# A change to a kernel

A Trainium2 kernel in Tile. Each change is traced through the code before it is run; then its result is given, and at the end why.

## The inputs

From the reference program:

~~~python
D_MODEL = 1024
BATCH = 1
SEQ = 256
DEPTH = 1
GLA_HEADS = 4
GLA_DK = 64
GLA_DV = 128
GLA_LOWRANK = 16
GLA_TAU = 16.0
GLA_CHUNK = 64
MOBA_HEADS = 8
MOBA_DH = 64
MOBA_BLOCK = 256
MOBA_TOPK = 3
MOBA_QCHUNK = 128
REL_BUCKETS = 32
REL_MAX_DIST = 128
MEM_LEN = 256
MEM_HEADS = 4
MEM_DH = 128
N_GROUPS = 4
EXPERTS_PER_GROUP = 8
N_EXPERTS = N_GROUPS * EXPERTS_PER_GROUP
TOPK_IN_GROUP = 2
D_EXPERT = 512
MOE_BLOCK = 128
EPS = 1e-6
GLA_QK = GLA_HEADS * GLA_DK
GLA_V = GLA_HEADS * GLA_DV
MOBA_W = MOBA_HEADS * MOBA_DH
MEM_W = MEM_HEADS * MEM_DH
IN_SPLITS = (GLA_QK, GLA_QK, GLA_V, GLA_V, GLA_LOWRANK, MOBA_W, MOBA_W, MOBA_W, D_MODEL, D_MODEL)
D_IN = sum(IN_SPLITS)
SPLIT_POINTS = tuple(sum(IN_SPLITS[:i + 1]) for i in range(len(IN_SPLITS) - 1))
DEPTH_2 = 2
DIFF_HEADS = 4
DIFF_HEAD_DIM = 64
DIFF_WIDTH = DIFF_HEADS * 2 * DIFF_HEAD_DIM
SB_HEADS = 8
SB_HEAD_DIM = 64
SB_WIDTH = SB_HEADS * SB_HEAD_DIM
IN_COLS = 3 * DIFF_WIDTH + 3 * SB_WIDTH + 2 * D_MODEL
def setup_inputs(seed=0):
    out = dict(first_inputs(seed))
    for name, value in second_inputs(seed + 1).items():
        if name != "x":
            out[name + "_2"] = value
    return out
def setup_inputs(seed=0):
    import zlib
    import numpy as np
    out = dict(_drawn_inputs(seed))
    spreads = {}
    factors = {'g_mem': 4.167,
     'g_cross': 3.888,
     'b_gate_2': 8.0,
     'diff_subln_2': 4.814,
     'norm_ffn_2': 3.074,
     'norm_final_2': 8.043,
     'g_moe': 3.242,
     'b_router_group': 8.0,
     'b_router_expert': 3.523}
    for name, (base, spread) in spreads.items():
        noise = np.random.default_rng([zlib.crc32(name.encode()), seed]).standard_normal(out[name].shape)
        drawn = base * np.exp(spread * noise) if base else spread * noise
        out[name] = __import__('jax').numpy.asarray(drawn.astype(out[name].dtype))
    for name, factor in factors.items():
        out[name] = (out[name] * factor).astype(out[name].dtype)
    return out
~~~

## The kernel

This version passes the check below. Parts that the changes do not touch are left out, as marked.

~~~python
import collections
import functools
import itertools
import math
from contextlib import ExitStack
import numpy as np
import concourse.bass as bass
import concourse.tile as tile
from concourse import mybir
from concourse._compat import with_exitstack
F32 = mybir.dt.float32
F32R = mybir.dt.float32r
I32 = mybir.dt.int32
AF = mybir.ActivationFunctionType
ALU = mybir.AluOpType
AX = mybir.AxisListType
P = 128
T = 256
NT = T // P
D = 1024
KD = D // P
KC = 2
RAW = 4
MOE_RAW = 15
LAG = 3
PAST = 12
E0_DOWN = 44
E0_FIRST = 3
OVER = 11
NATIVE = (3, 8, 13)
NATIVE_FROM = 3
NATIVE_TO = 13
NATIVE_END = ()
EPS = 1e-6
NEG = -1e30
BUCKET_FROM = [16, 19, 21, 24, 27, 31, 35, 40, 46, 52, 59, 67, 77, 87, 99, 113]
def _bucket(d):
    return d if d < 16 else 16 + sum(d >= b for b in BUCKET_FROM) - 1
def make_consts():
    i = np.arange(P)
    s, c = i[:, None], i[None, :]
    f = np.float32
    cols = {}
    cols["ident"] = (s == c).astype(f)
    cols["tri16"] = ((s <= c) & (s // 64 == c // 64)).astype(f) / f(16.0)
    cols["nlincl"] = -(s >= c).astype(f)
    cols["nones"] = -np.ones((P, P), f)
    cols["ones"] = np.ones((P, P), f)
    cols["before"] = (s < c).astype(f)
    cols["kltq"] = (s < c).astype(f)
    cneg = np.where(c <= s, 0.0, NEG).astype(f)
    cols["cneg"] = np.concatenate([np.zeros((P, P), f), cneg, cneg], 1)
    e, r = np.arange(64)[None, :] // 32, np.arange(64)[None, :] % 32
    cols["comb"] = ((s // 64 == e) & (s % 32 == r)).astype(f)
    cols["slots"] = np.broadcast_to(np.arange(32, dtype=f) - f(1000), (P, 32))
    cols["index"] = i.astype(f)[:, None]
    cols["down_from"] = np.broadcast_to(64 - np.arange(32, dtype=f), (P, 32))
    cols["order"] = np.broadcast_to(np.arange(32, dtype=f), (P, 32))
    oh = np.zeros((P, 384), f)
    for j in range(384):
        if j <= 255:
            oh[_bucket(255 - j), j] = 1.0
        else:
            oh[32, j] = NEG
    cols["bucket"] = oh
    inv = (10000.0 ** (-np.arange(0, 64, 2) / 64.0)).astype(f)
    ang = (np.arange(T, dtype=f)[:, None] * inv[None, :]).astype(f)
    cs, sn = np.cos(ang).astype(f), np.sin(ang).astype(f)
    cc = np.concatenate([cs, cs], 1)
    ss = np.concatenate([-sn, sn], 1)
    cols["cos"] = cc.reshape(NT, P, 64).transpose(1, 0, 2).reshape(P, NT * 64)
    cols["sin"] = ss.reshape(NT, P, 64).transpose(1, 0, 2).reshape(P, NT * 64)
    where, at = {}, 0
    for k in sum(GROUPS, ()):
        where[k] = (at, cols[k].shape[1])
        at += cols[k].shape[1]
    table = np.ascontiguousarray(np.concatenate([cols[k] for k in where], 1).astype(f))
    return table, where
GROUPS = (("ident", "ones", "before", "comb", "slots", "index", "down_from", "order"), ("tri16", "bucket"),
          ("cos", "sin", "cneg", "kltq", "nlincl", "nones"))
CONSTS, WHERE = make_consts()
@with_exitstack
def forward(ctx: ExitStack, tc: tile.TileContext, a: dict, out: bass.AP, dbg=None, upto=99):
    nc = tc.nc
    mm = nc.tensor.matmul
    const = ctx.enter_context(tc.tile_pool(name="const", bufs=1))
    big = ctx.enter_context(tc.tile_pool(name="big", bufs=1))
    wraw = ctx.enter_context(tc.tile_pool(name="wraw", bufs=RAW))
    whi = ctx.enter_context(tc.tile_pool(name="whi", bufs=4))
    wlo = ctx.enter_context(tc.tile_pool(name="wlo", bufs=4))
    tmp = ctx.enter_context(tc.tile_pool(name="tmp", bufs=2))
    gbp = ctx.enter_context(tc.tile_pool(name="gbp", bufs=1))
    sml = ctx.enter_context(tc.tile_pool(name="sml", bufs=3))
    psm = ctx.enter_context(tc.tile_pool(name="psm", bufs=4, space=bass.MemoryType.PSUM))
    pst = ctx.enter_context(tc.tile_pool(name="pst", bufs=2, space=bass.MemoryType.PSUM))
    psa = ctx.enter_context(tc.tile_pool(name="psa", bufs=2, space=bass.MemoryType.PSUM))
    dram = ctx.enter_context(tc.tile_pool(name="dram", bufs=1, space=bass.MemoryType.DRAM))
    def new(pool, shape, dt=F32, name="t", **kw):
        return pool.tile(shape, dt, name=name, tag=name, **kw)
    def bcast_rows(ap, n=P):
        return bass.AP(tensor=ap.tensor, offset=ap.offset, ap=[[0, n]] + [list(x) for x in ap.ap])
    x = new(big, [P, NT, D], name="x")
    ctab = {}
    def constants(pool, names, eng):
        first, end = WHERE[names[0]][0], sum(WHERE[names[-1]])
        v = new(pool, [P, end - first], name="c_" + names[0])
        eng.dma_start(out=v, in_=a["consts"][:, first:end])
        for k in names:
            ctab[k] = v[:, WHERE[k][0] - first:sum(WHERE[k]) - first]
    constants(const, GROUPS[0][:1], nc.scalar)
    for t in range(NT):
        nc.sync.dma_start(out=x[:, t], in_=a["x"][0, t * P:(t + 1) * P, :])
    cst = ctab.get
    ident = cst("ident")
    mhalf = new(const, [P, 8], name="mhalf")
    nc.vector.memset(mhalf, -0.5)
    def rstd_of(ss, n, dim, name):
        v = new(sml, [P, 8], name="v_" + name)
        nc.vector.tensor_scalar(v[:, :n], ss, 1.0 / dim, EPS, op0=ALU.mult, op1=ALU.add)
        r = new(sml, [P, 8], name="r_" + name)
        nc.gpsimd.tensor_tensor(r[:, :n], v[:, :n], mhalf[:, :n], op=ALU.pow)
        return r
    def gain(ap, pool=gbp, eng=nc.sync):
        g = new(pool, [P, D], name="gain")
        eng.dma_start(out=g, in_=bcast_rows(ap))
        return g
    def split(pool, shape, name):
        return new(pool, shape, F32R, name=name + "h"), new(pool, shape, F32R, name=name + "l")
    def free(ins):
        return ins
    def transpose_split(src, hi, lo, t, nk, scale=None, order=free):
        ps = new(pst, [P, 4, P], name="tp")
        for k in range(nk):
            order(nc.tensor.transpose(ps[:, k, :], src[:, k * P:(k + 1) * P], ident))
        h, l = hi[:, :, t * P:(t + 1) * P], lo[:, :, t * P:(t + 1) * P]
        if scale is None:
            order(nc.scalar.activation(h, ps[:, :nk], AF.Copy))
            order(nc.vector.tensor_sub(l, ps[:, :nk], h.bitcast(F32)))
        else:
            nc.scalar.activation(h, ps[:, :nk], AF.Copy, scale=scale)
            nc.vector.scalar_tensor_tensor(l, ps[:, :nk], scale, h.bitcast(F32), op0=ALU.mult, op1=ALU.subtract)
    def new_h(pool=big, pre="h"):
        return [split(pool, [P, 4, T], pre + n) for n in "AB"]
    def slices(*halves):
        return [(h[0][:, k], h[1][:, k]) for h in halves for k in range(h[0].shape[1])]
    class Norm:
        def __init__(self, g, pool=big, pre="h"):
            self.g, self.h = g, new_h(pool, pre)
            self.ss = new(sml, [P, 2, NT], name="ss" + pre)
        def feed(self, src, t, half, order=free):
            hs = slice(half * 512, half * 512 + 512)
            xg = new(tmp, [P, 512], name="xg")
            order(nc.vector.tensor_mul(xg, src, self.g[:, hs]))
            transpose_split(xg, *self.h[half], t, 4, order=order)
            sq = new(tmp, [P, 512], name="sq", bufs=1)
            order(nc.scalar.activation(sq, src, AF.Square, accum_out=self.ss[:, half, t:t + 1]))
        def done(self):
            s2 = new(sml, [P, NT], name="s2")
            nc.vector.tensor_add(s2, self.ss[:, 0], self.ss[:, 1])
            self.r = rstd_of(s2, NT, D, "n")
            self.xs = slices(*self.h)
            return self
        def scale(self, t):
            return self.r[:, t:t + 1]
    def norm_rows(src, g, out):
        ss = new(sml, [P, 1], name="ss")
        nc.scalar.activation(out, src, AF.Square, accum_out=ss)
        r = rstd_of(ss, 1, D, "n")
        nc.vector.scalar_tensor_tensor(out, src, r[:, 0:1], g, op0=ALU.mult, op1=ALU.mult)
    def scaled(dst, src, r, eng):
        if eng == "s":
            nc.scalar.activation(dst, src, AF.Copy, scale=r)
        else:
            nc.vector.tensor_scalar(dst, src, r, None, op0=ALU.mult)
    def keep(ins):
        return tc.keep_in_program_order(ins)
    def chunk(pool, tag, kc, n, dt=F32):
        v = new(pool, [P, KC, 512], dt, name=tag, **({"bufs": 2} if tag == "Y" else {}))
        return v if n == 512 else v.rearrange("p k n -> p (k n)")[:, 0:kc * n].rearrange("p (k n) -> p k n", n=n)
    def load(parts, kc, n, pool=wraw, tag="raw"):
        raw = chunk(pool, tag, kc, n)
        at = 0
        for src in parts:
            w = src.shape[1]
            nc.sync.dma_start(out=raw[:, :kc, at:at + w], in_=src.rearrange("(k p) n -> p k n", p=P))
            at += w
        return raw
    def high(raw, kc, n, order=free):
        h = chunk(whi, "wh", kc, n, F32R)
        order(nc.scalar.activation(h[:, :kc], raw[:, :kc], AF.Copy))
        return h
    def low(raw, h, kc, n, order=free):
        l = chunk(wlo, "wl", kc, n, F32R)
        order(nc.vector.tensor_sub(l[:, :kc], raw[:, :kc], h[:, :kc].bitcast(F32)))
        return l
    def halves(raw, kc, n, *order):
        h = high(raw, kc, n, *order)
        return h, low(raw, h, kc, n, *order)
    def wload(parts, kc, n):
        return halves(load(parts, kc, n), kc, n)
    def dense(xs, parts, n, evac, tail=1):
        nk = len(xs)
        ps = [new(psm, [P, 512], name="mm") for _ in range(NT)]
        step = KC if n == 512 else nk
        chunks = [(k0, min(step, nk - k0)) for k0 in range(0, nk, step)]
        def go(t, k0, kc, wh, wl):
            for i, (part, ww) in enumerate(((0, wh), (1, wh), (0, wl))):
                for k in range(kc):
                    mm(ps[t][:, :n], xs[k0 + k][part][:, t * P:(t + 1) * P], ww[:, k, :n],
                       start=(k0 == 0 and i == 0 and k == 0), stop=(k0 + kc == nk and i == 2 and k == kc - 1))
        held = []
# ... lines 212 to 222 left out
    def add_to_x(xs, W, then=None):
        for half in range(2):
            hs = slice(half * 512, (half + 1) * 512)
            def evac(t, ps):
                nc.vector.tensor_add(x[:, t, hs], x[:, t, hs], ps)
                if then:
                    then(x[:, t, hs], t, half)
            dense(xs, [W[:, hs]], 512, evac, tail=3 if half else 1)
    def dump(name, ap):
        if dbg is not None and name in dbg:
            nc.sync.dma_start(out=dbg[name], in_=ap)
    gmix = gain(a["g_mix"][0], eng=nc.gpsimd)
    nc.scalar.preload_act_table_set("natural_log_exp_and_others")
    n1 = Norm(gmix)
    for t in range(NT):
        for half in range(2):
# ... lines 239 to 242 left out
    mp = mix.enter_context(tc.tile_pool(name="mixp", bufs=1))
# ... lines 244 to 283 left out
    def evac(t, pp):
        qk = new(tmp, [P, 512], name="rows")
        scaled(qk, pp, n1.scale(t), "s")
        ps = new(pst, [P, 4, P], name="tp")
        for k in range(4):
            nc.tensor.transpose(ps[:, k, :], qk[:, k * P:(k + 1) * P], ident)
        ts = slice(t * P, (t + 1) * P)
        nc.vector.scalar_tensor_tensor(qe[:, :, ts], ps[:, 0:2], 0.125, qe[:, :, ts], op0=ALU.mult, op1=ALU.mult)
        nc.vector.tensor_mul(ke[:, :, ts], ke[:, :, ts], ps[:, 2:4])
        nc.vector.scalar_tensor_tensor(qi[:, :, ts], ps[:, 0:2], 0.125, qi[:, :, ts], op0=ALU.mult, op1=ALU.mult)
        nc.vector.tensor_mul(kd[:, :, ts], kd[:, :, ts], ps[:, 2:4])
# ... lines 295 to 304 left out
    bdram = dram.tile([8, 384], F32, name="bdram")
    nc.gpsimd.dma_start(out=bdram, in_=brow)
    rdram = dram.tile([P, 8 * 384], F32, name="rdram")
# ... lines 308 to 333 left out
    def rows_into(dst, nrm):
        return lambda t, ps: scaled(dst[:, t], ps, nrm.scale(t), "sv"[t])
# ... lines 336 to 356 left out
    def rows_T(dst, nrm, scale=1.0):
        def evac(t, pp):
            qm = new(tmp, [P, 512], name="rows")
            scaled(qm, pp, nrm.scale(t), "vs"[t])
            ps = new(pst, [P, 4, P], name="tp")
            for k in range(4):
                nc.tensor.transpose(ps[:, k, :], qm[:, k * P:(k + 1) * P], ident)
            nc.scalar.activation(dst[:, :, t * P:(t + 1) * P], ps, AF.Copy, scale=scale)
        return evac
# ... lines 366 to 388 left out
    for t in range(NT):
        nc.sync.dma_start(out=mem[:, t], in_=a["mem"][0, t * P:(t + 1) * P, :])
    nmem = Norm(gain(a["g_mem"]), mp, "m")
    for half in range(2):
        for t in range(NT):
            nmem.feed(mem[:, t, half * 512:half * 512 + 512], t, half)
    nmem.done()
    def softmax_scores(h, ps, qT, kT, rows, j):
        mm(ps[:, 0:256], qT[rows, j, P:2 * P], kT[rows, j, 0:256], start=True, stop=True)
        mm(ps[:, 256:384], qT[rows, j, 0:P], kT[rows, j, 0:P], start=True, stop=True)
# ... lines 399 to 409 left out
    def transpose_probs(p, pool):
        ps = new(pst, [P, 512], name="tp")
        for b in range(3):
            nc.tensor.transpose(ps[:, b * P:(b + 1) * P], p[:, b * P:(b + 1) * P], ident)
        pT = new(pool, [P, 3, P], name="pT", bufs=2)
        nc.any.tensor_copy(pT, ps[:, 0:384].rearrange("p (b q) -> p b q", b=3))
        return pT
# ... lines 417 to 426 left out
    for t in range(NT):
# ... lines 428 to 430 left out
        transpose_split(om, *omT, t, 4)
    kTc = new(big, [P, 4, T], name="kTc")
    vc = new(big, [P, NT, 512], name="vc")
    w_ckv = a["w_ckv"][0]
    dense(nmem.xs, [w_ckv[:, 0:512]], 512, rows_T(kTc, nmem))
    dense(nmem.xs, [w_ckv[:, 512:1024]], 512, rows_into(vc, nmem))
    rg = new(mp, [P, NT, 512], name="rg")
    dense(n1.xs, [w_in[:, 1024:1536]], 512, rows_into(rg, n1))
    zg = new(mp, [P, 2, NT, D], name="zg")
    def gates(nrm, zg, W, base, bias=None):
        for i in range(4):
            def evac(t, ps):
                dst = zg[:, i // 2, t, (i % 2) * 512:(i % 2) * 512 + 512]
                if bias is None:
                    scaled(dst, ps, nrm.scale(t), "s")
                else:
                    nc.vector.scalar_tensor_tensor(dst, ps, nrm.scale(t), bias[:, i * 512:(i + 1) * 512], op0=ALU.mult, op1=ALU.add)
            dense(nrm.xs, [W[:, base + 512 * i:base + 512 * (i + 1)]], 512, evac)
    def gate_tanh(zg):
        for i in range(2):
            nc.scalar.activation(zg[:, i], zg[:, i], AF.Tanh, scale=0.5)
    def merge(pool, zg, o1, o2, names, W1, W2, Wout, then):
        for half in range(2):
            hs = slice(half * 512, (half + 1) * 512)
            def evac(t, ps):
                nc.vector.scalar_tensor_tensor(zg[:, 0, t, hs], zg[:, 0, t, hs], 1.0, ps, op0=ALU.add, op1=ALU.mult)
            dense(slices(o1), [W1[:, hs]], 512, evac)
        halves = []
        for half in range(2):
# ... lines 460 to 462 left out
            def evac(t, ps):
                nc.vector.scalar_tensor_tensor(zg[:, 1, t, hs], zg[:, 1, t, hs], 1.0, ps, op0=ALU.add, op1=ALU.mult)
                nc.vector.tensor_add(zg[:, 0, t, hs], zg[:, 0, t, hs], zg[:, 1, t, hs])
                transpose_split(zg[:, 0, t, hs], *m, t, 4, scale=0.5)
            dense(slices(o2), [W2[:, hs]], 512, evac, tail=2 if half else 1)
        add_to_x(slices(*halves), Wout, then)
    gates(n1, zg, w_in, 3088)
    ogT = split(mp, [P, 4, T], "mA")
    for t in range(NT):
        th = new(mp, [P, 512], name="th", bufs=2)
        nc.scalar.activation(th, rg[:, t], AF.Tanh, scale=0.5)
        nc.vector.scalar_tensor_tensor(th, th, 1.0, rg[:, t], op0=ALU.add, op1=ALU.mult)
        nc.vector.tensor_mul(th, th, gglab)
        nc.vector.tensor_mul(og[:, t], og[:, t], th)
        transpose_split(og[:, t], *ogT, t, 4, scale=0.5)
    gate_tanh(zg)
    n2 = Norm(gain(a["g_cross"][0]))
    merge(mp, zg, ogT, omT, ("mA", "mB"), a["w_proj_gla"][0], a["w_proj_moba"][0], a["w_out"][0], n2.feed)
    n2.done()
    mix.close()
    rawstack = ExitStack()
    rowp = rawstack.enter_context(tc.tile_pool(name="rowp", bufs=1, reuse_waits="tile"))
    moeraw = rawstack.enter_context(tc.tile_pool(name="moeraw", bufs=MOE_RAW, reuse_waits="tile"))
    def finish():
        for t in range(NT):
            nc.sync.dma_start(out=out[0, t * P:(t + 1) * P, :], in_=x[:, t])
    if upto <= 1:
        return finish()
    with tc.tile_pool(name="crossp", bufs=1, reuse_waits="tile") as cp:
        qTc = new(cp, [P, 4, T], name="qTc")
        dense(n2.xs, [a["w_cq"][0]], 512, rows_T(qTc, n2, 128.0 ** -0.5), tail=2)
        oT = split(cp, [P, 4, T], "ocT")
        pm = []
        for h in range(4):
            ps = new(psm, [P, NT, T], name="mm")
            for t in range(NT):
                mm(ps[:, t], qTc[:, h, t * P:(t + 1) * P], kTc[:, h], start=True, stop=True)
            nm = new(sml, [P, NT], name="nm")
            nc.vector.tensor_reduce(nm, ps, axis=AX.X, op=ALU.max, negate=True)
            p = new(cp, [P, NT, T], name="pc", bufs=4)
            sm = new(sml, [P, NT], name="sm")
            for t in range(NT):
                nc.scalar.activation(p[:, t], ps[:, t], AF.Exp, bias=nm[:, t:t + 1], accum_out=sm[:, t:t + 1])
            rc = new(sml, [P, NT], name="rc")
            nc.vector.reciprocal(rc, sm)
            for t in range(NT):
                nc.vector.tensor_scalar(p[:, t], p[:, t], rc[:, t:t + 1], None, op0=ALU.mult)
            pm.append(p)
        for h in range(4):
            p = pm[h]
            pt = new(pst, [P, NT, T], name="tp")
            for b in range(2):
                for t in range(NT):
                    nc.tensor.transpose(pt[:, b, t * P:(t + 1) * P], p[:, t, b * P:(b + 1) * P], ident)
            pT = new(cp, [P, NT, T], name="pTc", bufs=2)
            nc.any.tensor_copy(pT, pt)
            po = new(psa, [P, 512], name="at")
            for b in range(2):
                mm(po[:, 0:T], vc[:, b, h * P:(h + 1) * P], pT[:, b], start=(b == 0), stop=(b == 1))
            nc.scalar.activation(oT[0][:, h], po[:, 0:T], AF.Copy)
            nc.vector.tensor_sub(oT[1][:, h], po[:, 0:T], oT[0][:, h].bitcast(F32))
        gmoe = gain(a["g_moe"][0])
        xgm = new(cp, [P, NT, D], name="xgm")
        ssm = new(sml, [P, 2, NT], name="ssm")
        hTf = [new(big, [P, 4, T], F32R, name=n).bitcast(F32) for n in ("hAh", "hBh")]
        pl = []
        def logits(t, half):
            for k in range(4 * half, 4 * half + 4):
                keep(mm(pl[t][:, 0:36], hTf[half][:, k % 4, t * P:(t + 1) * P], wr[:, k], start=(k == 0), stop=(k == KD - 1)))
        def feed_moe(src, t, half):
            hs = slice(half * 512, half * 512 + 512)
            if half and t == 0:
                pl.extend(new(psm, [P, 512], name="mm") for _ in range(NT))
                for i in range(NT):
                    logits(i, 0)
            nc.vector.tensor_mul(xgm[:, t, hs], src, gmoe[:, hs])
            ps = new(pst, [P, 4, P], name="tp")
            for k in range(4):
                keep(nc.tensor.transpose(ps[:, k, :], xgm[:, t, half * 512 + k * P:half * 512 + (k + 1) * P], ident))
            sq = new(tmp, [P, 512], name="sq", bufs=1)
            nc.scalar.activation(sq, src, AF.Square, accum_out=ssm[:, half, t:t + 1])
            nc.scalar.copy(hTf[half][:, :, t * P:(t + 1) * P], ps)
            if half and t:
                logits(0, 1)
        xr = new(rowp, [P, NT, D], name="xr")
        wr = new(rowp, [P, KD, 36], name="wr")
        nc.gpsimd.dma_start(out=wr[:, :, 0:4], in_=a["w_router_group"][0].rearrange("(k p) n -> p k n", p=P))
        nc.gpsimd.dma_start(out=wr[:, :, 4:36], in_=a["w_router_expert"][0].rearrange("(k p) n -> p k n", p=P))
        rb = new(rowp, [P, 36], name="rb")
        nc.gpsimd.dma_start(out=rb[:, 0:4], in_=bcast_rows(a["b_router_group"][0]))
        nc.gpsimd.dma_start(out=rb[:, 4:36], in_=bcast_rows(a["b_router_expert"][0]))
        add_to_x(slices(oT), a["w_co"][0], feed_moe)
        ss = new(sml, [P, NT], name="s2")
        nc.vector.tensor_add(ss, ssm[:, 0], ssm[:, 1])
        rm = rstd_of(ss, NT, D, "m")
        logits(1, 1)
        lg = new(rowp, [P, NT, 36], name="lg")
        for t in range(NT):
            nc.vector.scalar_tensor_tensor(lg[:, t], pl[t][:, 0:36], rm[:, t:t + 1], rb, op0=ALU.mult, op1=ALU.add)
        for t in range(NT):
            keep(nc.scalar.activation(xr[:, t], xgm[:, t], AF.Copy, scale=rm[:, t:t + 1]))
    if upto <= 2:
        return finish()
    moe = ExitStack()
    mp = moe.enter_context(tc.tile_pool(name="moep", bufs=1, reuse_waits="tile"))
    mp2 = moe.enter_context(tc.tile_pool(name="moep2", bufs=1, reuse_waits="tile"))
    shared = [(big, "hAl"), (big, "hAh"), (big, "hBh")] + [(wraw, "raw")] * RAW
    free = [(moeraw, "raw")] * MOE_RAW + [(big, n) for n in ("kTc", "vc", "hBl")] + [(gbp, "gain")]
    raws = itertools.chain(shared[3:] + free + shared[:1], [(mp, "Y")] * 2, shared[3:] + free + shared[:1], itertools.cycle(shared[3:] + free + shared[:3]))
    closing = []
    def nextraw():
        return next(v for v in raws if not closing or v[0] not in (big, gbp) or v[1] in ("kTc", "vc"))
    wg, wu, wd = a["w_exp_gate"][0], a["w_exp_up"][0], a["w_exp_down"][0]
    def product(lhs, W, nk):
        acc = [new(psa, [P, 512], name="at") for _ in range(NT)]
        for k0 in range(0, nk, KC):
            raw = load([W[k0 * P:(k0 + KC) * P, :]], KC, 512, *nextraw())
            for t in range(NT):
                for k in range(KC):
                    keep(mm(acc[t], lhs(k0 + k, t), raw[:, k], start=(k0 + k == 0), stop=(k0 + k == nk - 1)))
                yield
        return acc
    e0 = []
    def expert0():
        def rows(k, t):
            return hTf[k // 4][:, k % 4, t * P:(t + 1) * P]
        acc = yield from product(rows, wg[0], KD)
        yield
        h0 = new(mp, [P, NT, 512], name="Y", bufs=2)
        for t in range(NT):
            keep(nc.scalar.activation(h0[:, t], acc[t], AF.Sigmoid, scale=rm[:, t:t + 1]))
            keep(nc.vector.scalar_tensor_tensor(h0[:, t], acc[t], rm[:, t:t + 1], h0[:, t], op0=ALU.mult, op1=ALU.mult))
        acc = yield from product(rows, wu[0], KD)
        yield
        for t in range(NT):
            keep(nc.vector.scalar_tensor_tensor(h0[:, t], acc[t], rm[:, t:t + 1], h0[:, t], op0=ALU.mult, op1=ALU.mult))
        yield
        hT0 = new(mp, [P, 4, T], name="Y", bufs=2)
        for t in range(NT):
            ps = new(pst, [P, 4, P], name="tp")
            for k in range(4):
                keep(nc.tensor.transpose(ps[:, k, :], h0[:, t, k * P:(k + 1) * P], ident))
            keep(nc.scalar.copy(hT0[:, :, t * P:(t + 1) * P], ps))
        e0.append(hT0)
    def expert0_down():
        hT0 = e0[0]
        for half in range(2):
            hs = slice(half * 512, (half + 1) * 512)
            acc = yield from product(lambda k, t: hT0[:, k, t * P:(t + 1) * P], wd[0, :, hs], 4)
            for t in range(NT):
                keep(nc.vector.scalar_tensor_tensor(x[:, t, hs], acc[t], wt[:, t, 0:1], x[:, t, hs], op0=ALU.mult, op1=ALU.add))
    side = expert0()
    for _ in range(E0_FIRST):
        next(side)
    def s3(name, n):
        return new(mp, [P, NT, n], name=name)
    def b3(v, n):
        return v.to_broadcast([P, NT, n])
    counting = new(rowp, [P, 2, P], F32R, name="counting")
    before, ones = counting[:, 0], counting[:, 1]
    nc.gpsimd.tensor_copy(before, cst("before"))
    nc.gpsimd.tensor_copy(ones, cst("ones"))
    def each(v):
        return v.rearrange("p t (g o) -> p t g o", o=1).to_broadcast([P, NT, 4, 8])
    def by_group(v):
        return v.rearrange("p t (g e) -> p t g e", g=4)
    tt, stt = nc.vector.tensor_tensor, nc.vector.scalar_tensor_tensor
    order, down_from = cst("order"), cst("down_from")
    def first_max(v, n, name, op=ALU.is_equal):
        m, at, mi, oh = s3("m" + name, 1), s3("at" + name, n), s3("mi" + name, 1), s3("oh" + name, n)
        nc.vector.tensor_reduce(m, v, axis=AX.X, op=ALU.max)
        for t in range(NT):
            stt(at[:, t], v[:, t], m[:, t], down_from[:, 0:n], op0=ALU.is_equal, op1=ALU.mult)
        nc.vector.tensor_reduce(mi, at, axis=AX.X, op=ALU.max)
        keep(tt(oh, at, b3(mi, n), op=op))
        return m, oh
    gm, others = first_max(lg[:, :, 0:4], 4, "g", ALU.not_equal)
    em = s3("em", 32)
    stt(by_group(em), each(others), NEG, by_group(lg[:, :, 4:36]), op0=ALU.mult, op1=ALU.add)
    m1, oh1 = first_max(em, 32, "a")
    em2 = s3("em2", 32)
    stt(em2, oh1, -3e38, em, op0=ALU.mult, op1=ALU.add)
    m2, oh2 = first_max(em2, 32, "b")
    am = new(mp, [P, NT, 32], F32R, name="am")
    keep(tt(am, oh1, oh2, op=ALU.add))
    pk = new(psm, [P, NT, 32], name="mm")
    keep(mm(pk[:, 0], before, am[:, 0], start=True, stop=True))
    keep(mm(pk[:, 1], before, am[:, 1], start=True, stop=False))
    keep(mm(pk[:, 1], ones, am[:, 0], start=False, stop=True))
    key = s3("key", 32)
    keep(stt(key, am.bitcast(F32), -1000.0, pk, op0=ALU.mult, op1=ALU.add))
    xs2 = [new(mp, [P, KD, 3, 2, 32], F32R, name="xs%d" % i) for i in range(2)]
    hs2 = []
    for v in xs2:
        nc.gpsimd.memset(v[:, :, 1].bitcast(F32), 0.0)
    comb = cst("comb")
    slots = cst("slots")
    sels, Yg, sT = {}, {}, {}
    UNITS = [(1 + 2 * u, 2 + 2 * u) for u in range(7)] + [(15,)] + [(2 * u, 2 * u + 1) for u in range(8, 16)]
    last = len(UNITS) - 1
    agenda, clock = collections.defaultdict(list), [0]
    def at(n, fn, *args):
        if n <= 0:
            fn(*args)
        else:
            agenda[clock[0] + n].append((fn, args))
    def tick():
        clock[0] += 1
        for fn, args in agenda.pop(clock[0], ()):
            fn(*args)
    def flush():
        while agenda:
            tick()
    def select(u):
        n = sum(len(v) for v in UNITS[u:u + 2])
        e0 = UNITS[u][0]
        sel = sels[u] = new(mp2, [P, NT, 4, 32], name="sel")
        if n < 4:
            nc.gpsimd.memset(sel[:, :, n:], 0.0)
        keep(tt(sel[:, :, 0:n], key[:, :, e0:e0 + n].rearrange("p t (e o) -> p t e o", o=1).to_broadcast([P, NT, n, 32]),
                slots[:, None, None, :].to_broadcast([P, NT, n, 32]), op=ALU.is_equal))
    def take(u, k0):
        ps = new(pst, [P, 4, 2, 2, 32], name="tp")
        for k in range(4):
            for t in range(NT):
                keep(mm(ps[:, k].rearrange("p u e r -> p (u e r)"), xr[:, t, (k0 + k) * P:(k0 + k + 1) * P],
                        sels[u][:, t].rearrange("p e r -> p (e r)"), start=(t == 0), stop=(t == NT - 1)))
        return ps
    def put(k0, ps, units=(0, 1)):
        views = [(xs2[i][:, k0:k0 + 4, 0::2], ps[:, :, i]) for i in units]
        for v, src in views:
            keep(nc.scalar.copy(v[:, :, :, 0], src))
        for v, src in views:
            keep(tt(v[:, :, :, 1], src, v[:, :, :, 0].bitcast(F32), op=ALU.subtract))
    def gather(u, first, step, lag):
        select(u)
        for i in range(2):
            at(first + step * i, lambda k0: at(lag, put, k0, take(u, k0)), 4 * i)
# ... lines 701 to 723 left out
    wodram = dram.tile([16, T], F32, name="wodram")
    iddram = dram.tile([17], I32, name="iddram")
    def past_slots():
# ... lines 727 to 754 left out
        nc.gpsimd.dma_start(out=iddram.rearrange("(o n) -> o n", o=1), in_=ids)
    def parts(xf, e, nk, last, acc, W, col):
        def go(k0, *ww):
            for w in ww:
                for k in range(KC):
                    lhs = xf[:, k0 + k, e * 64:e * 64 + P]
                    keep(mm(acc, lhs.bitcast(F32) if len(ww) == 1 else lhs, w[:, k],
                            start=(e == 0 and k0 == 0 and w is ww[0] and k == 0),
                            stop=(e == last and k0 + KC == nk and w is ww[-1] and k == KC - 1)))
        return [(W[k0 * P:(k0 + KC) * P, col:col + 512], functools.partial(go, k0)) for k0 in range(0, nk, KC)]
    ahead, ready = collections.deque(), collections.deque()
    def stream(chunks, unit, native=NATIVE):
        for i, (src, go) in enumerate(chunks):
            if ready:
                go(*ready.popleft())
            else:
                raw = ahead.popleft() if ahead else load([src], KC, 512, *nextraw())
                go(*([raw] if i in native and NATIVE_FROM <= unit <= NATIVE_TO else halves(raw, KC, 512, keep)))
            tick()
    def flat(v):
        return v.rearrange("p k a b c -> p k (a b c)")
# ... lines 776 to 787 left out
        def turn():
            for t in range(NT):
                nc.tensor.transpose(ps[:, t * P:(t + 1) * P], selw[:, t].rearrange("p e d r -> p (e d r)"), ident)
            at(LAG, read)
        def read():
            sT[u] = new(mp, [P, T], name="selT", bufs=4)
            keep(nc.scalar.copy(sT[u], ps[:, 0:T]))
        at(2, turn)
    def up_chunks(u, G=None, U=None):
        return [c for e, x_ in enumerate(UNITS[u]) for acc, W in ((G, wg), (U, wu))
                for c in parts(flat(xs2[u % 2]), e, KD, len(UNITS[u]) - 1, acc, W[x_], 0)]
    def up(u):
        G, U = new(psm, [P, 512], name="mm"), new(psm, [P, 512], name="mm")
        at(2 if u else PAST, weights, u)
        stream(up_chunks(u, G, U), u)
        gu = [new(tmp, [P, 512], name="rows") for _ in range(2)]
        ps = new(psm, [P, 2, 4, 64], name="mm")
        def read(i, v):
            keep(nc.scalar.copy(gu[i], v))
            for k in range(4):
                keep(mm(ps[:, i, k], gu[i][:, k * P:(k + 1) * P], comb, start=True, stop=True))
        def hidden():
            if u < 2:
                hs2.append(new(mp, [P, 4, 3, 2, 32], F32R, name="hs%d" % u))
                nc.gpsimd.memset(hs2[u][:, :, 1].bitcast(F32), 0.0)
            hs = hs2[u % 2]
            hid = new(mp2, [P, 4, 64], name="hid")
            keep(nc.scalar.activation(hid, ps[:, 0], AF.Sigmoid))
            keep(nc.vector.tensor_mul(hid, hid, ps[:, 0]))
            keep(nc.vector.tensor_mul(hid, hid, ps[:, 1]))
            hv = hid.rearrange("p k (e r) -> p k e r", e=2)
            keep(nc.scalar.copy(hs[:, :, 0::2, 0], hv))
            keep(tt(hs[:, :, 0::2, 1], hv, hs[:, :, 0::2, 0].bitcast(F32), op=ALU.subtract))
        at(LAG - 4, read, 0, G)
        at(LAG, read, 1, U)
        at(LAG + 2, hidden)
    def down_chunks(u, Y=(None, None)):
        return [c for e, x_ in enumerate(UNITS[u]) for half in range(2)
                for c in parts(flat(hs2[u % 2]), e, 4, len(UNITS[u]) - 1, Y[half], wd[x_], half * 512)]
    def down(u):
        Y = [new(psa, [P, 512], name="at") for _ in range(2)]
        stream(down_chunks(u, Y), u)
        Yg[u] = new(mp, [P, 2, 512], name="Y", bufs=2)
        for half in range(2):
            at(LAG - 2 + 2 * half, lambda *v: keep(nc.scalar.copy(*v)), Yg[u][:, half], Y[half])
    def scatter(units, first, step, lag):
        def piece(t, half):
            hs = slice(half * 512, (half + 1) * 512)
            ps = new(pst, [P, 512], name="tp")
            for i, u in enumerate(units):
                mm(ps, sT[u][:, t * P:(t + 1) * P], Yg[u][:, half], start=(i == 0), stop=(i == len(units) - 1))
            at(lag, read, t, half, hs, ps)
        def read(t, half, hs, ps):
            keep(nc.vector.tensor_add(x[:, t, hs], x[:, t, hs], ps))
        for half in range(2):
            for t in range(NT):
                at(first + step * (2 * half + t), piece, t, half)
    def to_all(v):
        ps = new(pst, [P, 512], name="tp")
        keep(mm(ps, cst("ones")[0:1], v[0:1], start=True, stop=True))
        at(LAG, lambda: keep(nc.scalar.copy(v, ps)))
    def overflow():
        n = nc.values_load(ids[0:1, 16:17], min_val=0, max_val=15)
        hTo = [new(big, [P, 4, T], F32R, name=v).bitcast(F32) for v in ("hAh", "hBh")]
        hh = new(big, [P, 4, T], F32R, name="hAl").bitcast(F32)
        with tc.For_i(0, n, 1) as i:
            idt = new(mp, [1, 1], I32, name="idt")
            nc.sync.dma_start(out=idt, in_=iddram[bass.ds(i, 1)].rearrange("(o n) -> o n", o=1))
            for t in range(NT):
                for half in range(2):
                    hs = slice(half * 512, half * 512 + 512)
                    ps = new(pst, [P, 4, P], name="tp")
                    for k in range(4):
                        nc.tensor.transpose(ps[:, k, :], xr[:, t, half * 512 + k * P:half * 512 + (k + 1) * P], ident)
                    nc.scalar.copy(hTo[half][:, :, t * P:(t + 1) * P], ps)
            wot = new(mp, [P, NT], name="wot")
            nc.sync.dma_start(out=wot, in_=wodram[bass.ds(i, 1)].rearrange("o (t p) -> p (o t)", p=P))
            e = nc.values_load(idt[0:1, 0:1], min_val=0, max_val=31)
            for j in range(4):
                js = slice(j * P, (j + 1) * P)
                pg_, pu_ = new(psa, [P, 512], name="at"), new(psa, [P, 512], name="at")
                for ps, W in ((pg_, wg), (pu_, wu)):
                    ww = new(wraw, [P, KD, P], name="raw")
                    nc.sync.dma_start(out=ww, in_=W[bass.ds(e, 1), :, js].rearrange("o (k p) n -> p (o k) n", p=P))
                    for k in range(KD):
                        mm(ps[:, 0:T], ww[:, k], hTo[k // 4][:, k % 4], start=(k == 0), stop=(k == KD - 1))
                sg = new(tmp, [P, 512], name="rows")
                nc.scalar.activation(sg[:, 0:T], pg_[:, 0:T], AF.Sigmoid)
                nc.vector.tensor_mul(sg[:, 0:T], sg[:, 0:T], pg_[:, 0:T])
                nc.vector.tensor_mul(hh[:, j], sg[:, 0:T], pu_[:, 0:T])
            for half in range(2):
                hsl = slice(half * 512, (half + 1) * 512)
                py = [new(psa, [P, 512], name="at") for _ in range(NT)]
                for k0 in range(0, 4, KC):
                    ww = new(wraw, [P, KC, 512], name="raw")
                    nc.sync.dma_start(out=ww, in_=wd[bass.ds(e, 1), k0 * P:(k0 + KC) * P, hsl].rearrange("o (k p) n -> p (o k) n", p=P))
                    for t in range(NT):
                        for k in range(KC):
                            mm(py[t], hh[:, k0 + k, t * P:(t + 1) * P], ww[:, k], start=(k0 + k == 0), stop=(k0 + k == 3))
                for t in range(NT):
                    stt(x[:, t, hsl], py[t], wot[:, t:t + 1], x[:, t, hsl], op0=ALU.mult, op1=ALU.add)
    def spread(side, step=1):
        if next(side, at) is not at:
            at(step, spread, side, step)
    first = [load([src], KC, 512, *nextraw()) for src, _ in up_chunks(0)[:4]]
    firsth = [high(v, KC, 512, keep) for v in first]
    select(0)
    taken = [take(0, k0) for k0 in (0, 4)]
    for i in range(2):
        ready.append((firsth[i], low(first[i], firsth[i], KC, 512, keep)))
    for i in range(2):
        put(4 * i, taken[i], (0,))
    for i in range(2, 4):
        ready.append((firsth[i], low(first[i], firsth[i], KC, 512, keep)))
    for i in range(2):
        at(2, put, 4 * i, taken[i], (1,))
    at(LAG + 1, spread, shares())
    spread(side, 2)
    at(PAST, spread, past_slots(), LAG)
    at(E0_DOWN, spread, expert0_down())
    for u in range(last + 1):
        if u == last:
            closing.append(True)
            gf, g12 = new(gbp, [P, D], name="gain"), new(mp, [P, D], name="xs0")
            nc.gpsimd.dma_start(out=gf[0:1], in_=bcast_rows(a["g_final"], 1))
            nc.gpsimd.dma_start(out=g12[0:1], in_=bcast_rows(a["norm_attn_2"][0], 1))
            nc.gpsimd.tensor_tensor(g12[0:1], g12[0:1], gf[0:1], op=ALU.mult)
            for i, (v, half) in enumerate(itertools.product((gf, g12), range(2))):
                at(4 + 2 * i, to_all, v[:, half * 512:half * 512 + 512])
        up(u)
        if u == OVER:
            for (src, _), v in zip(down_chunks(u - 1) + up_chunks(u + 1), itertools.takewhile(lambda v: v not in shared, raws)):
                ahead.append(load([src], KC, 512, *v))
            overflow()
        if u % 2 and u < last:
            gather(u + 1, 1, 2, 3)
        if u:
            down(u - 1)
            if u % 2 == 0:
                scatter([u - 2, u - 1], LAG + 2, 3, 2)
    sums = [[new(psm, [P, 512], name="mm") for _ in range(NT)] for _ in range(2)]
    Y = [new(psa, [P, 512], name="at") for _ in range(2)]
    Yg[last] = new(mp, [P, 2, 512], name="Y", bufs=2)
    n3 = Norm(g12)
    ss2 = new(sml, [P, 2, NT], name="ss2")
    def hs(half):
        return slice(half * 512, half * 512 + 512)
    def add(t, half, u):
        lhs, rhs = (ident, x[:, t, hs(half)]) if u is None else (sT[u][:, t * P:(t + 1) * P], Yg[u][:, half])
        keep(mm(sums[half][t], lhs, rhs, start=(u is None), stop=(u == last)))
    def rows_out(half):
        keep(nc.scalar.copy(Yg[last][:, half], Y[half]))
    both = [(t, half) for half in range(2) for t in range(NT)]
    for i, v in enumerate(both):
        at(1 + i, add, *v, None)
        at(5 + i, add, *v, last - 1)
    at(5, rows_out, 0)
    chunks = down_chunks(last, Y)
    stream([chunks[i] for i in (0, 1, 4, 5, 2, 3, 6, 7)], NATIVE_TO, NATIVE_END)
    rows_out(1)
    flush()
    xg, tp = {}, {}
    def feed(v):
        t, half = v
        xg[v] = new(tmp, [P, 512], name="xg")
        keep(nc.vector.tensor_mul(xg[v], sums[half][t], g12[:, hs(half)]))
    def turn(v):
        tp[v] = new(pst, [P, 4, P], name="tp")
        for k in range(4):
            keep(nc.tensor.transpose(tp[v][:, k, :], xg[v][:, k * P:(k + 1) * P], ident))
    def place(v, part):
        t, half = v
        h, l = (w[:, :, t * P:(t + 1) * P] for w in n3.h[half])
        if part == 0:
            keep(nc.scalar.activation(h, tp[v], AF.Copy))
        else:
            keep(nc.vector.tensor_sub(l, tp[v], h.bitcast(F32)))
    def store(v):
        t, half = v
        keep(nc.scalar.copy(x[:, t, hs(half)], sums[half][t]))
    a0, a1, b0, b1 = both
    for v in (a0, a1):
        add(*v, last)
        store(v)
        feed(v)
    turn(a0)
    add(*b0, last)
    place(a0, 0)
    place(a0, 1)
    turn(a1)
    add(*b1, last)
    store(b0)
    feed(b0)
    place(a1, 0)
    place(a1, 1)
    turn(b0)
    store(b1)
    feed(b1)
    place(b0, 0)
    place(b0, 1)
    turn(b1)
    place(b1, 0)
    place(b1, 1)
    for t, half in both:
        sq = new(tmp, [P, 512], name="sq", bufs=1)
        nc.scalar.activation(sq, x[:, t, hs(half)], AF.Square, accum_out=n3.ss[:, half, t:t + 1])
    n3.done()
    for t, half in both:
        v = x[:, t, hs(half)]
        nc.vector.tensor_mul(v, v, gf[:, hs(half)])
        sq = new(tmp, [P, 512], name="sq", bufs=1)
        nc.scalar.activation(sq, v, AF.Square, accum_out=ss2[:, half, t:t + 1])
    s2 = new(sml, [P, NT], name="s2")
    nc.vector.tensor_add(s2, ss2[:, 0], ss2[:, 1])
    nc.vector.tensor_mul(s2, s2, n3.r[:, 0:NT])
    nc.vector.tensor_mul(s2, s2, n3.r[:, 0:NT])
    r2 = rstd_of(s2, NT, D, "f")
    for t in range(NT):
        nc.vector.tensor_scalar(x[:, t], x[:, t], n3.scale(t), None, op0=ALU.mult)
    r12 = new(sml, [P, 8], name="r12")
    nc.vector.tensor_mul(r12[:, 0:NT], n3.r[:, 0:NT], r2[:, 0:NT])
    n3.r = r12
    moe.close()
    rawstack.close()
    if upto <= 3:
        return finish()
    const2 = ctx.enter_context(tc.tile_pool(name="const2", bufs=1, reuse_waits="tile"))
    constants(const2, GROUPS[2], nc.gpsimd)
    ct, snt = cst("cos").rearrange("p (t d) -> p t d", t=NT), cst("sin").rearrange("p (t d) -> p t d", t=NT)
    cneg, kltq, nlincl, nones = cst("cneg"), cst("kltq"), cst("nlincl"), cst("nones")
    def heads8(v):
        return v.rearrange("p (h d) -> p h d", h=8)
    def layer(l, nrm, nxt):
        lam_init = 0.8 - 0.6 * math.exp(-0.3 * l)
        W = a["w_in_2"][l]
        tc.keep_in_program_order(nc.scalar.preload_act_table_set("natural_log_exp_and_others"))
        with tc.tile_pool(name="attp%d" % l, bufs=1, reuse_waits="tile") as ap:
            lp = new(ap, [P, 4, 64], name="lp")
            nc.gpsimd.dma_start(out=lp, in_=bcast_rows(a["diff_lambda_2"][l]))
            lq = new(ap, [P, 2, 64], name="lq")
            nc.vector.tensor_mul(lq, lp[:, 0::2], lp[:, 1::2])
            nlam = new(ap, [P, 2], name="nlam")
            nc.vector.tensor_reduce(nlam, lq, axis=AX.X, op=ALU.add)
            nc.scalar.activation(nlam, nlam, AF.Exp)
            nc.vector.tensor_sub(nlam[:, 0:1], nlam[:, 1:2], nlam[:, 0:1])
            nc.vector.tensor_scalar(nlam[:, 0:1], nlam[:, 0:1], -lam_init, None, op0=ALU.add)
            sub = new(ap, [P, P], name="sub")
            nc.gpsimd.dma_start(out=sub, in_=bcast_rows(a["diff_subln_2"][l]))
            nc.vector.tensor_scalar(sub, sub, 1.0 - lam_init, None, op0=ALU.mult)
            bg = new(ap, [P, 2 * D], name="bg")
            nc.gpsimd.dma_start(out=bg, in_=bcast_rows(a["b_gate_2"][l]))
            def to_T(src, dst, t, scale=1.0):
                ps = new(pst, [P, 4, P], name="tp")
                for k in range(4):
                    nc.tensor.transpose(ps[:, k, :], src[:, k * P:(k + 1) * P], ident)
                nc.scalar.activation(dst[:, :, t * P:(t + 1) * P], ps, AF.Copy, scale=scale)
            qkT = [new(ap, [P, 4, T], name=n) for n in ("dqT", "dkT")]
            for i in range(2):
                def evac(t, ps):
                    ra, rb_ = new(tmp, [P, 512], name="rows"), new(ap, [P, 512], name="th", bufs=2)
                    src, a8, b8, r = heads8(ps), heads8(ra), heads8(rb_), nrm.scale(t)
                    def times(o, v, c):
                        nc.vector.scalar_tensor_tensor(o, v, r, c.to_broadcast(list(o.shape)), op0=ALU.mult, op1=ALU.mult)
                    times(a8, src, ct[:, t:t + 1])
                    times(b8[:, :, 0:32], src[:, :, 32:64], snt[:, t:t + 1, 0:32])
                    times(b8[:, :, 32:64], src[:, :, 0:32], snt[:, t:t + 1, 32:64])
                    nc.vector.tensor_add(ra, ra, rb_)
                    to_T(ra, qkT[i], t, scale=0.125 if i == 0 else 1.0)
# ... lines 1056 to 1104 left out
            def diag(v):
                return v.rearrange("p (b q) -> p b q", b=3)[:, 0::2]
# ... lines 1107 to 1134 left out
            gate_tanh(zg)
            n5 = Norm(gain(a["norm_ffn_2"][l]))
            merge(ap, zg, odT, osT, ("odT", "osT"), a["w_o_diff_2"][l], a["w_o_sb_2"][l], a["w_out_2"][l], n5.feed)
            n5.done()
        Wf = a["w_ffn_in_2"][l]
        F = Wf.shape[1] // 2
        NF = F // P
        with tc.tile_pool(name="ffnp%d" % l, bufs=1, reuse_waits="tile") as fp:
            gT = split(fp, [P, NF, T], "gT")
            for b in range(F // 256):
                def evac(t, ps):
                    sg = new(tmp, [P, 512], name="rows")[:, 0:256]
                    r = n5.scale(t)
                    nc.scalar.activation(sg, ps[:, 0:256], AF.Sigmoid, scale=r)
                    nc.vector.scalar_tensor_tensor(sg, ps[:, 0:256], r, sg, op0=ALU.mult, op1=ALU.mult)
                    nc.vector.scalar_tensor_tensor(sg, ps[:, 256:512], r, sg, op0=ALU.mult, op1=ALU.mult)
                    transpose_split(sg, gT[0][:, 2 * b:2 * b + 2], gT[1][:, 2 * b:2 * b + 2], t, 2)
# ... lines 1152 to 1155 left out
        return n6.done() if n6 else None
    n4 = layer(0, n3, lambda: Norm(gain(a["norm_attn_2"][1])))
    if upto <= 4:
        return finish()
    class Last:
        def __init__(self):
            self.g = gain(a["norm_final_2"])
            self.ss = new(sml, [P, 2, NT], name="ssl")
        def feed(self, src, t, half):
            sq = new(tmp, [P, 512], name="sq", bufs=1)
            nc.scalar.activation(sq, src, AF.Square, accum_out=self.ss[:, half, t:t + 1])
            nc.vector.tensor_mul(src, src, self.g[:, half * 512:half * 512 + 512])
            if half:
                s2 = new(sml, [P, 1], name="sl2")
                nc.vector.tensor_add(s2, self.ss[:, 0, t:t + 1], self.ss[:, 1, t:t + 1])
                r = rstd_of(s2, 1, D, "l")
                nc.vector.tensor_scalar(x[:, t], x[:, t], r[:, 0:1], None, op0=ALU.mult)
                nc.sync.dma_start(out=out[0, t * P:(t + 1) * P, :], in_=x[:, t])
        def done(self):
            return None
    layer(1, n4, Last)
_INS = ['x', 'mem', 'g_mem', 'rel_bias', 'g_mix', 'w_in', 'w_alpha_up', 'b_alpha', 'g_gla_head', 'w_proj_gla',
# ... lines 1178 to 1181 left out
def kernel(**inputs):
# ... lines 1183 to 1186 left out
    for name in _INS + ["consts"]:
        v = CONSTS if name == "consts" else np.ascontiguousarray(inputs[name])
        arrays[f"in_{name}_dram"] = v
        args[name] = nc.dram_tensor(f"in_{name}_dram", v.shape, mybir.dt.from_np(v.dtype), kind="ExternalInput").ap()
    out = nc.dram_tensor("out_dram", (1, T, D), F32, kind="ExternalOutput").ap()
# ... lines 1192 to 1196 left out
~~~

## The check

Each version is built for the chip and then run in the instruction-level simulator with its race detector on. The run must end, and the outputs must be finite and agree with the reference within bounds. A version can fail by a data race, a semaphore race, a deadlock, NaN or inf, wrong values, a read of memory that it has not written, or a refusal by the build. The simulator fills memory that was never written with NaN and refuses most reads of bytes that still belong to an earlier tile. Tile gives a tile its slot at its first write; tiles of one tag take their slots in the order in which the code first writes them, while other ready work may be reordered; a deadlock over slots is found when the kernel is built.

## Change 1, to the kernel above

~~~diff
--- before.py
+++ after.py
@@ -27,7 +27,8 @@
 E0_DOWN = 44
 E0_FIRST = 3
 OVER = 11
-NATIVE = (3, 8, 13)
+GAINS = 8
+NATIVE = (3,11)
 NATIVE_FROM = 3
 NATIVE_TO = 13
 NATIVE_END = ()
@@ -908,12 +909,13 @@
     for u in range(last + 1):
         if u == last:
             closing.append(True)
-            gf, g12 = new(gbp, [P, D], name="gain"), new(mp, [P, D], name="xs0")
+        if u == last - 1:
+            gf, g12 = new(gbp, [P, D], name="gain"), chunk(moeraw, "raw", KC, 512).rearrange("p k n -> p (k n)")
             nc.gpsimd.dma_start(out=gf[0:1], in_=bcast_rows(a["g_final"], 1))
             nc.gpsimd.dma_start(out=g12[0:1], in_=bcast_rows(a["norm_attn_2"][0], 1))
             nc.gpsimd.tensor_tensor(g12[0:1], g12[0:1], gf[0:1], op=ALU.mult)
             for i, (v, half) in enumerate(itertools.product((gf, g12), range(2))):
-                at(4 + 2 * i, to_all, v[:, half * 512:half * 512 + 512])
+                at(GAINS + 2 * i, to_all, v[:, half * 512:half * 512 + 512])
         up(u)
         if u == OVER:
             for (src, _), v in zip(down_chunks(u - 1) + up_chunks(u + 1), itertools.takewhile(lambda v: v not in shared, raws)):
@@ -941,11 +943,11 @@
     for i, v in enumerate(both):
         at(1 + i, add, *v, None)
         at(5 + i, add, *v, last - 1)
-    at(5, rows_out, 0)
     chunks = down_chunks(last, Y)
     stream([chunks[i] for i in (0, 1, 4, 5, 2, 3, 6, 7)], NATIVE_TO, NATIVE_END)
+    flush()
+    rows_out(0)
     rows_out(1)
-    flush()
     xg, tp = {}, {}
     def feed(v):
         t, half = v
~~~

### Trace

1. Diff, hunk by hunk.
   - Constants: `GAINS = 8` is added, and `NATIVE` goes from `(3, 8, 13)` to `(3,11)`.
   - Unit loop: `closing.append(True)` stays under `u == last`. The creation of `gf` (pool gbp, tag "gain", one buffer) moves to `u == last - 1`. `g12` moves from mp "xs0" to a moeraw "raw" slot. The `to_all` delays go from 4, 6, 8, 10 to 8, 10, 12, 14 ticks.
   - Tail: `at(5, rows_out, 0)` goes. `flush()` now precedes `rows_out(0)` and `rows_out(1)`.

2. NATIVE. `stream` uses `i in native` only to choose between `[raw]` and `halves(...)`. In `go`, `len(ww) == 1` bitcasts lhs to F32 to match a raw F32 weight. Index 11 is inside the 16 chunks of an up pair and absent from the 8 of a down pair. Start and stop flags come from `ww[0]` and `ww[-1]`, so both forms open and close the group. The number of raw loads is unaffected. Closed.

3. g12's shape and bytes. `chunk(moeraw, "raw", KC, 512)` is [P, 2, 512], and the rearrange makes it [P, 1024]. The DMA writes row 0, GpSimd multiplies row 0 in SBUF, and `to_all` reads `v[0:1]` through a one-row matmul and copies all 128 rows back over v. `feed` reads it later. All four calls fall due within 14 ticks, while up(14) alone ticks 16 times. Every byte is written before its reader, and no illegal operand appears.

4. g12's slot. One of 15 moeraw slots is held to the end. Other "raw" tiles there are released by their own matmuls or splits, so 14 slots still circulate. Closed.

5. gf's slot. `gbp` has `bufs=1` and tag "gain". gf is read by `nc.vector.tensor_mul(v, v, gf[:, hs(half)])` after the whole unit loop, so its slot is occupied from u = 14 to then. Question: does anything else ask for "gain" between? `free` contains `(gbp, "gain")`, and `nextraw` skips gbp only when `closing` is non-empty. `closing` is filled at u = 15, and last = 7 + 1 + 8 - 1 = 15. So all of u = 14 is unprotected.

6. Position of `raws`. The first part is 4 + 19 + 1 = 24 entries, then 2 "Y", then 24, so 50 before the cycle. The cycle has 26 entries: 0–3 wraw, 4–18 moeraw, 19 kTc, 20 vc, 21 hBl, 22 gain, 23 hAl, 24 hAh, 25 hBh.

7. Draws up to u = 11's look-ahead. Expert 0 makes 4 + 4 + 4 = 12. Up(0..11) makes 11 × 16 + 8 = 184, the four in `first` included. Down(0..9) makes 9 × 8 + 4 = 76. The sum is 272, and (272 - 50) mod 26 = 14. `takewhile` hands over entries 14 to 22, nine loads kept in `ahead`, then draws and discards entry 23, hAl, which is in `shared`.

8. Draws up to u = 14. Up(0..13) makes 13 × 16 + 8 = 216, down(0..12) makes 12 × 8 + 4 = 100, and expert 0 makes 12: 328, plus the discarded one, 329. (329 - 50) mod 26 = 19. The nine `ahead` tiles are long consumed. Up(14) therefore draws 19 kTc, 20 vc, 21 hBl, and as its fourth chunk 22, `(gbp, "gain")`. The bodies of `shares`, `past_slots` and `weights` are left out; an unseen draw there could shift this. Still, u = 14 makes 16 + 8 = 24 draws out of 26 positions, so only a start at 23 or 24 would miss entry 22.

9. Consequence. gf's DMA is written in the code before `up(u)`, so gf gets the sole "gain" slot first, and tiles of one tag are first written in code order. The fourth raw load of up(14) needs that slot. It waits for gf's release, which waits for the final multiply on x. That multiply needs n3's preceding work and sums, which need `Y` and `Yg` from down(14) and down(15), which need the hidden values of up(14). Up(14)'s accumulation into G cannot stop without the fourth chunk. The cycle is closed. Formerly `closing` was set just before gf was created, and no later draw named gbp.

10. Tail. `flush()` empties the agenda, which holds the `add` calls and unit 14's copies. `rows_out(0)` then reads Y[0] after chunks 0, 1, 4, 5 finished it, and `add(*v, last)` comes later. No fault there.

11. Weighing. The native indices, g12 and the tail hold. The single "gain" slot asked for at the fourth chunk of up(14), while gf lives to the end, is met on every schedule. The forecast is a slot deadlock found when the kernel is built.

Verdict before the run: it deadlocks (chance of passing: 4 in 100).

### Result

The version deadlocked.

~~~text
DeadlockException: Deadlock detected!
Tile gain_6552 (needed by I-6553, InstDMACopy from kernel.py::186) is waiting for a slot of tag 'gain' (without tag= or offset=, a tile's tag is its name) of pool 'gbp' (bufs=1); all of that tag's slots are held by gain_6509.
Tile raw_6807 (needed by I-6808, InstDMACopy from kernel.py::186) is waiting for a slot of tag 'raw' (without tag= or offset=, a tile's tag is its name) of pool 'moeraw' (bufs=15); all of that tag's slots are held by raw_6510, raw_6641, raw_6653, raw_6664, raw_6676, raw_6687, raw_6707, raw_6718, raw_6728, raw_6743, raw_6747, raw_6763, raw_6773, raw_6783, raw_6796.
Tile raw_6844 (needed by I-6845, InstDMACopy from kernel.py::186) is waiting for a slot of tag 'raw' (without tag= or offset=, a tile's tag is its name) of pool 'wraw' (bufs=4); all of that tag's slots are held by raw_6596, raw_6608, raw_6618, raw_6630.
Tile kTc_7073 (needed by I-7074, InstDMACopy from kernel.py::186) is waiting for a slot of tag 'kTc' (without tag= or offset=, a tile's tag is its name) of pool 'big' (bufs=1); all of that tag's slots are held by kTc_6821.
Tile vc_7097 (needed by I-7098, InstDMACopy from kernel.py::186) is waiting for a slot of tag 'vc' (without tag= or offset=, a tile's tag is its name) of pool 'big' (bufs=1); all of that tag's slots are held by vc_6832.
If the tiles on a line above must be live at the same time, raise bufs= for their tag or give some of them another tag.
  line 1194, in kernel: with tile.TileContext(nc) as tc:
~~~

## Trying a fix

Steps 5, 8 and 9 found this: gain_6552, at I-6553, is up(14)'s weight load, and gain_6509, listed as holding gbp's only slot, is gf. The repair tried here withholds gbp from gf's creation onward, so closing.append(True) moves to u == last - 1.

~~~diff
--- before.py
+++ after.py
@@ -908,7 +908,6 @@
     at(E0_DOWN, spread, expert0_down())
     for u in range(last + 1):
-        if u == last:
+        if u == last - 1:
             closing.append(True)
-        if u == last - 1:
             gf, g12 = new(gbp, [P, D], name="gain"), chunk(moeraw, "raw", KC, 512).rearrange("p k n -> p (k n)")
             nc.gpsimd.dma_start(out=gf[0:1], in_=bcast_rows(a["g_final"], 1))
~~~

From u = 14 on, nextraw passes over gbp, so no load asks for gf's slot. It also passes over the four h tags; wraw's 4 slots, moeraw's 14 beside g12, kTc and vc still circulate. The to_all pairs at ticks 8, 10, 12, 14 with copies 3 later need at most two tp slots. The left-out body of weights is the remaining risk, with a likely tp tile freed by tick 7; passing is much more likely than not. Chance of passing: 91 in 100.

The patched version passed the check.

The patched version passes, which confirms that withholding gbp from `gf`'s creation onward cures the fault; it was not run on a chip. It gives up unit 14's use of hAl, hAh, hBh and hBl as landing places for loads, more than `gf` required. The forecast's tp tile in `weights` rests on left-out lines. GAINS, NATIVE and the moved `flush()` ran only together, so none is proven alone.

## Why change 1 failed

The deciding rule is in the checker's description: tiles of one tag are first written in the order in which the code writes them. A later "gain" tile therefore cannot take the slot ahead of `gf`, and with `bufs=1` it has no other to take.

Before the change, `closing.append(True)` stood just above the creation of `gf`, so `nextraw` skipped gbp for as long as `gf` lived.

On a chip. The build stops while the instructions are being ordered, so no program exists and nothing reaches a chip.

The trace in hindsight. Steps 5 to 9 decided it, and the recount holds: 24 + 2 + 24 = 50 entries before the cycle, 272 draws to the look-ahead, nine loads and one discard, 329 draws, position 19, gain as the fourth.

In step 10, "`flush()` empties the agenda, which holds the `add` calls and unit 14's copies" does not match the ticks. The adds fall due at ticks 1 to 8 and the copies at 1 and 3, and `stream` ticks 8 times over the last chunks, so they have run before `flush()`.

Step 8 left open an unseen draw in `shares`, `past_slots` or `weights`; the message fits the count. It also bears out step 4's 14 remaining moeraw slots. The patched version ran the moved `flush()` and `rows_out(0)` with the rest of the change and passed, in line with steps 2, 4 and 10 in finding no fault there.

To carry over. When a long-lived tile is created earlier in a kernel whose loads rotate over a list of pools, check that the flag that takes its tag out of the rotation moves with it, and count the draws that fall between the two.
